# A change to a kernel

A Trainium2 kernel in raw Bass. Each change is traced through the code before it is run; then its result is given, and at the end why.

## The inputs

From the reference program:

~~~python
D_MODEL = 1024
BATCH = 1
SEQ = 512
DEPTH = 1
D_SSM = 512
SSM_GROUP = 16
N_SSM_GROUPS = D_SSM // SSM_GROUP
SSM_STATE = 64
D_ATTN = 512
HEAD_DIM = 64
N_HEADS = D_ATTN // HEAD_DIM
D_MIX = D_SSM + D_ATTN
D_IN = D_SSM + 3 * D_ATTN
MOBA_BLOCK = 256
MOBA_TOPK = 3
Q_CHUNK = 32
N_BUCKETS = 32
MAX_DISTANCE = 128
N_MEM = 256
X_HEADS = 4
X_HEAD_DIM = 128
D_X = X_HEADS * X_HEAD_DIM
D_FF = 2816
CONV_W = 3
EPS = 1e-6
NEG = -1e30
kernel_name = 'hybrid_s5_moba_memxattn_convffn'
~~~

The reference program's inputs, by name, type and shape:

~~~text
x: float32 [1, 512, 1024]
mem: float32 [1, 256, 1024]
norm_mix: float32 [1, 1024]
w_in: float32 [1, 1024, 2048]
attn_qn: float32 [1, 64]
attn_kn: float32 [1, 64]
ssm_lam_re: float32 [1, 32, 64]
ssm_lam_im: float32 [1, 32, 64]
ssm_log_step: float32 [1, 32]
ssm_b_re: float32 [1, 32, 64, 16]
ssm_b_im: float32 [1, 32, 64, 16]
ssm_c_re: float32 [1, 32, 16, 64]
ssm_c_im: float32 [1, 32, 16, 64]
ssm_d: float32 [1, 512]
ssm_w_glu: float32 [1, 512, 512]
ssm_b_glu: float32 [1, 512]
gnorm_ssm: float32 [1, 512]
gnorm_attn: float32 [1, 512]
w_out: float32 [1, 1024, 1024]
rel_bias: float32 [32, 8]
norm_xattn: float32 [1, 1024]
norm_mem: float32 [1, 1024]
x_wq: float32 [1, 1024, 512]
x_wkv: float32 [1, 1024, 1024]
x_wo: float32 [1, 512, 1024]
x_qn: float32 [1, 128]
x_kn: float32 [1, 128]
norm_ffn: float32 [1, 1024]
ffn_w_up: float32 [1, 1024, 5632]
ffn_conv_w: float32 [1, 3, 1, 5632]
ffn_conv_b: float32 [1, 5632]
ffn_w_down: float32 [1, 2816, 1024]
~~~

## The kernel

This version passes the check below. Parts that the changes do not touch are left out, as marked.

~~~python
import math
from contextlib import ExitStack
import numpy as np
import concourse.bass as bass
from concourse import mybir
T = 512
TT = T // 128
D = 1024
KD = D // 128
DS = 512
G, CG, NS = 32, 16, 64
GP = G // 2
H, HD = 8, 64
M = 256
MT = M // 128
# ... lines 16 to 18 left out
EPS = 1e-6
NEG = -1e30
NB, MAXD = 32, 128
L = 8
NC = T // L
QG = 8
NQ = G // QG
# ... lines 26 to 30 left out
COL = {}
_at = 0
for _n, _k in GAINS:
    COL[_n] = _at
# ... lines 35 to 52 stand in the diff
TURN3 = 2 * math.pi - TURN1 - TURN2
TOP = 3.141592
def bucket_table():
    t = np.zeros((NB + 1, 384), np.float32)
# ... lines 57 to 68 left out
def layer(nc, A, out):
# ... lines 70 to 76 left out
    with ctx:
        def sb(name, shape, dt=f32):
            return ctx.enter_context(nc.sbuf_tensor(name, shape, dt))
        def sem(name):
            return ctx.enter_context(nc.semaphore(name))
        wring = sb("wring", [128, 4, 2, 1024], f32r)
        xs = sb("xs", [128, 2, KD, T], f32r)
# ... lines 84 to 86 left out
        ones = sb("ones", [128, 1])
        lsrow = sb("lsrow", [GP, 2])
        relb = sb("relb", [NB + 1, H])
        gcol = sb("gcol", [128, NG])
# ... lines 91 to 103 left out
        def region(at, *dims):
            n = int(np.prod(dims))
            v = F[:, at:at + n]
            if len(dims) == 1:
                return v
            names = "abcd"[:len(dims)]
            return v.rearrange(f"p ({' '.join(names)}) -> p {' '.join(names)}",
                               **{k: d for k, d in zip(names, dims)})
# ... lines 112 to 114 left out
        R0 = 4096
        ca = region(R0, 2, 2, QP * (L + 1) * CG)
        kt = region(R0 + 3328, QG, 128)
        toep = region(R0 + 4352, QG, 128)
        ub = region(R0 + 5376, G, NC)
        craw = region(R0 + 5376, 2, 4, 128)
        zb = region(R0 + 7424, 2, QP, NC)
        dtmp = region(R0 + 7936, 4, QP, NC)
        ptmp = region(R0 + 8960, 2, 576)
        yb = region(R0 + 10112, 512)
        bmat = region(R0 + 10112, 2, GP, CG)
        yst = region(R0 + 10624, 512)
        cmat = region(R0 + 11136, 3, GP, CG)
        bb = region(R0 + 11904, 2, GP, CG)
        pbuf = region(R0, 2, 512)
        ptb = region(R0 + 1024, 2, 512)
# ... lines 131 to 141 stand in the diff
        prow = region(R0 + 8320, 3, 128)[0:GP]
        qk = region(R1 + 2048, TT, 512)
        sg = region(R1 + 2048, 4, 512)
        gffn = region(0, D)
        xbc = qk[:, 2, :]
        x3row = region(R1 + 4096, 2, D)
        vrow = region(R1 + 4096, TT, 512)
        mrow = region(R1 + 4096, 2048)
        R2 = R1 + 6144
        w1p = [region(at, 2, 512) for at in (R0 + 2304, R2 + 2048, R2 + 3072, R0 + 2304)]
        turn_at = [region(at, GP, NC) for at in (R0 + 1152, R2)]
        qT = region(R2, 4, T)
        qz = [qT, qz_odd]
        kT = region(R2 + 2048, 4, T)
        head_sq = {"q": qz_odd, "k": kT}
        xr = region(R2, TT, D)
        cv = region(R2, 4, T)
# ... lines 159 to 169 left out
        t_in = [sem(f"t_in{q}") for q in range(NQ)]
        sy_out = [sem(f"sy_out{q}") for q in range(NQ)]
        y_in = [sem(f"y_in{q}") for q in range(NQ)]
# ... lines 173 to 179 left out
        hi_done, lo_done = sem("hi_done"), sem("lo_done")
        unit_used = sem("unit_used")
        bank_full = [sem(f"bank_full{i}") for i in range(8)]
        bank_free = [sem(f"bank_free{i}") for i in range(8)]
# ... lines 184 to 190 stand in the diff
        stp_ready, sa_ready, mag_ready = sem("stp_ready"), sem("sa_ready"), sem("mag_ready")
        ang_ready, sin_ready = sem("ang_ready"), sem("sin_ready")
        den_ready, turn_ready, ph_ready = sem("den_ready"), sem("turn_ready"), sem("ph_ready")
        w1p_ready, ca_ready = sem("w1p_ready"), sem("ca_ready")
        ab_ready, pw_ready = sem("ab_ready"), sem("pw_ready")
        mem_ready, zz_ready = sem("mem_ready"), sem("zz_ready")
        gelu_ready, glu_in, hb_ready = sem("gelu_ready"), sem("glu_in"), sem("hb_ready")
        y2_ready, ysq_ready, ysum_ready = sem("y2_ready"), sem("ysq_ready"), sem("ysum_ready")
        ym_ready = sem("ym_ready")
# ... lines 200 to 204 left out
        def use(bank, name):
            uses[name] = (bank, fills[bank])
            fills[bank] += 1
        def plan():
# ... lines 209 to 213 left out
            use(6, "cr"); use(7, "cm"); use(4, "xb"); use(5, "par"); use(6, "relb")
            for m in range(4):
                use(m, f"u{m}")
            def four(pre):
                for i in range(4):
                    use(6 + i % 2, f"{pre}{i}")
            for p in "qkv":
                for t in range(TT):
                    use(t, f"{p}{t}")
            for q in range(NQ):
                use(4, f"w1r{q}"); use(5, f"w1i{q}"); use(6, f"ka{q}"); use(7, f"kb{q}")
                use(4, f"vr{q}"); use(5, f"vi{q}")
                if q > 0:
                    four(("qt", "m", "kt")[q - 1])
                use(6, f"ye{q}"); use(7, f"yo{q}")
            for s in range(TT * H):
                use(3 + s % 2, f"sc{s}"); use(6, f"pt{s}")
# ... lines 231 to 238 stand in the diff
                    use((2 * t + half) % 3, f"g{t}{half}")
            for t in range(TT):
                for half in range(2):
                    use((2 * t + half + 2) % 4, f"o{t}{half}")
                    use(4 + (2 * t + half) % 4, f"x2{t}{half}")
            for t in range(TT):
                use(t % 3, f"qx{t}"); use(min(t, 2), f"qxt{t}")
            for s in range(TT * XH):
                use(3 + s % 3, f"xs{s}"); use(6, f"xp{s}")
            for t in range(TT):
                use(7, f"xpv{t}"); use(XO_BANK[t], f"xo{t}")
                for half in range(2):
                    use(W_BANK[2 * t + half], f"w{t}{half}")
            for t in range(TT):
                for half in range(2):
                    use(4 + (2 * t + half) % 4, f"x3{t}{half}")
            for j in range(2 * FT):
                use(j % 4, f"f{j}")
            for b in range(8):
# ... lines 258 to 264 stand in the diff
        def wait_unit(eng, u, r=0):
            if u in DONE:
                bank, n = uses[DONE[u]]
                eng.wait_ge(bank_full[bank], r + (n + 1))
            else:
                eng.wait_ge(unit_used, r * 4 + sum(v not in DONE for v in range(u + 1)))
# ... lines 271 to 275 left out
        def filled(ins, name):
            ins.then_inc(bank_full[uses[name][0]], 1)
        def read(eng, name, r=0):
            bank, n = uses[name]
            eng.wait_ge(bank_full[bank], r + (n + 1))
            return pb[bank]
        def drained(ins, name):
            ins.then_inc(bank_free[uses[name][0]], 1)
        def after_drain(eng, name, r=0):
            bank, n = uses[name]
            eng.wait_ge(bank_free[bank], r + (n + 1))
# ... lines 287 to 291 left out
        def pt_evac(eng, copy, s):
# ... lines 293 to 295 left out
            drained(copy(ptb[:, s % 2, 0:n], read(eng, f"pt{s}")[:, 0:n]), f"pt{s}")
        def xp_evac(eng, copy, s):
            if s >= 2:
                wait_values(eng, s - 2, XH, "xpv", TT * (H - 1))
            drained(copy(ptb[:, s % 2, 0:M], read(eng, f"xp{s}")[:, 0:M]), f"xp{s}")
        def to_tokens(a):
            return a.rearrange("p (k i) -> p i k", i=L)
        w_in = A["w_in"][0].rearrange("(k p) n -> p k n", p=128)
        w_kv = A["x_wkv"][0].rearrange("(k p) n -> p k n", p=128)
# ... lines 305 to 310 left out
        def chunk_src(c, r=0):
            u = 2 * c
            if u < U_Q:
                return w_in[:, :, 256 * c:256 * c + 256]
# ... lines 315 to 328 stand in the diff
            if u < U_XO:
                j = (u - U_XQ) // 2
                return w_xq[:, 4 * j:4 * j + 4, :]
            if u < U_UP:
                p = (u - U_XO) // 2
                return w_xo[:, :, 512 * p:512 * p + 512]
            if u < U_DOWN:
                i, p = (u - U_UP) // 4, (u - U_UP) // 2 % 2
                return w_up[:, :, bass.ds(r * 256 + (DF * p + 256 * i), 256)]
            return w_dn[:, bass.ds(r * 4 + (u - U_DOWN), 2), :]
# ... lines 339 to 345 stand in the diff
            return 2, 512
        def raw_unit(u):
            r = raw[:, u // 2 % 2, :]
            a, b = unit_dims(u)
            if b in (128, 256) or U_OUT <= u < U_XQ:
# ... lines 351 to 369 left out
        def split_hi(act, u, r=0):
            if u == 0:
                act.wait_ge(first_in, 16)
            else:
                act.wait_ge(raw_in[u // 2 % 2], r * 16 + 16 * (u // 4 + 1))
            if u >= 4:
                wait_unit(act, u - 4, r)
            g = unit_gain(u)
            if g is None:
                ins = nc.scalar.activation(w_unit(u, 0), raw_unit(u), ACT.Copy)
            else:
                for k in range(2):
                    ins = nc.scalar.activation(w_unit(u, 0)[:, k, :], raw_unit(u)[:, k, :], ACT.Copy,
                                               scale=gcol[:, g + k:g + k + 1])
            ins.then_inc(hi_done, 1)
        def split_lo(dve, u, r=0):
            dve.wait_ge(hi_done, r * 4 + (u + 1))
            g = unit_gain(u)
            if g is None:
                ins = nc.vector.tensor_tensor(w_unit(u, 1), raw_unit(u), w_unit(u, 0).bitcast(f32), ALU.subtract)
            else:
                for k in range(2):
                    ins = nc.vector.scalar_tensor_tensor(
                        out=w_unit(u, 1)[:, k, :], in0=raw_unit(u)[:, k, :], scalar=gcol[:, g + k:g + k + 1],
                        in1=w_unit(u, 0)[:, k, :].bitcast(f32), op0=ALU.mult, op1=ALU.subtract)
            ins.then_inc(lo_done, 1)
        def split_next(eng, split, i, j):
            if isinstance(i, int) and i == FT // 2 - 1:
                split(eng, U_DOWN + j)
            else:
                split(eng, U_UP + 4 + j, i)
# ... lines 401 to 404 left out
        EV = [("x", TT, D), ("mem", MT, D), ("q", TT * H, HD), ("k", TT * H, HD), ("ss", TT, DS),
              ("mk", MT * XH, XD), ("ya", TT, DS), ("x2", TT, D)]
        EV += [(f"qx{t}", XH, XD) for t in range(TT)] + [(f"x3{t}", 1, D) for t in range(TT)]
        EVN = {n: i for i, (n, _, _) in enumerate(EV)}
        EVC, at = {}, 0
        for n, k, _ in EV:
            EVC[n] = at
            at += k
        sq = sb("sq", [128, at])
        ms = sb("ms", [128, at])
        rs = sb("rs", [128, at])
        rt = sb("rt", [128, 2, 32])
# ... lines 417 to 423 stand in the diff
        n_sq = [0]
        def row_square(act, event, t, row):
            if n_sq[0] > 0:
# ... lines 427 to 429 left out
            to = {"x": junk, "me": junk, "ya": junk_ya}.get(event[0:2], junk_late)
            nc.scalar.activation(to[:, 0:row.shape[1]], row, ACT.Square, accum_out=sq[:, c:c + 1])\
# ... lines 432 to 434 left out
        def _(sync):
# ... lines 436 to 476 left out
            def u_read(groups, done):
                v = scr_u.rearrange("(g c) i k -> i c g k", c=CG)
                for d in range(L):
                    sync.dma_start(ub[d * CG:(d + 1) * CG, groups, :], v[L - 1 - d][:, groups, :]).then_inc(done, 16)
# ... lines 481 to 509 left out
            sync.wait_ge(su_out, 16 * (NQ - 1))
# ... lines 511 to 518 left out
            after_drain(sync, f"vi{NQ - 1}")
# ... lines 520 to 527 left out
            sync.wait_ge(zz_ready, NQ)
# ... lines 529 to 549 left out
        def _(pool):
            n_step = [0]
            def link(ins):
                n_step[0] += 1
                ins.then_inc(pool_step, 1)
                pool.wait_ge(pool_step, n_step[0])
# ... lines 556 to 579 left out
            def ts(o, a, s1, s2, o1, o2):
                return nc.gpsimd.tensor_scalar(o, a, s1, s2, o1, o2)
# ... lines 582 to 592 left out
            ts(c(7), c(7), TOP, -TOP, ALU.min, ALU.max).then_inc(ang_ready, 1)
# ... lines 594 to 618 left out
            def pow_event(i):
                name, w, _ = EV[i]
                pool.wait_ge(ms_ready, i + 1)
                nc.gpsimd.tensor_tensor(ev(rs, name), ev(ms, name), mhalf[:, 0:w], ALU.pow).then_inc(pow_ready, 1)
            pow_event(EVN["x"])
            pool.wait_ge(pow_ready, 1)
# ... lines 625 to 639 left out
            def ca_table(q):
# ... lines 641 to 657 left out
                nc.gpsimd.tensor_tensor(o[1], t1, t2, ALU.subtract).then_inc(ca_ready, 1)
# ... lines 659 to 661 left out
            pow_event(EVN["mem"])
# ... lines 663 to 670 left out
            read(pool, "w1i0")
            w1p_table(3)
            ca_table(3)
            pow_event(EVN["k"])
# ... lines 675 to 682 stand in the diff
                if name == "ss":
                    for n in (1, 2):
# ... lines 685 to 693 stand in the diff
            n_step = [0]
            def link(ins):
                n_step[0] += 1
                ins.then_inc(act_step, 1)
                act.wait_ge(act_step, n_step[0])
            def A_(o, i, f, **k):
                return nc.scalar.activation(o, i, f, **k)
            def inv_root(name):
                act.wait_ge(ms_ready, EVN[name] + 1)
                w = EV[EVN[name]][1]
                link(A_(rt[:, 0, 0:w], ev(ms, name), ACT.Ln))
                A_(ev(rs, name), rt[:, 0, 0:w], ACT.Exp, scale=-0.5).then_inc(rs_ready, 1)
            def x_half_hi(half, ds):
                for d in ds:
                    p = read(act, f"x{'ac'[half]}{d // 2}")
                    A_(xs[:, 0, d, half * 256:half * 256 + 256], p[:, d % 2 * 256:d % 2 * 256 + 256], ACT.Copy,
                       scale=nmix[:, d:d + 1]).then_inc(act_hi, 1)
# ... lines 711 to 719 left out
            A_(sp[:, 2, :], lam[:, 2 * GP:3 * GP], ACT.Exp).then_inc(stp_ready, 1)
# ... lines 721 to 725 left out
            A_(sp[:, 6, :], sp[:, 3, :], ACT.Exp, scale=float(L)).then_inc(mag_ready, 1)
            act.wait_ge(ang_ready, 1)
            A_(sp[:, 8, :], sp[:, 7, :], ACT.Sin)
            A_(sp[:, 10, :], sp[:, 7, :], ACT.Sin, scale=0.5).then_inc(sin_ready, 1)
            x_half_hi(1, HIGH)
            split_hi(act, 2)
            split_hi(act, 3)
# ... lines 733 to 735 left out
            split_hi(act, U_Q)
            for i, name in enumerate(("cr", "cm")):
                p = read(act, name)
                for half in range(2):
                    rows = slice(half * NS, (half + 1) * NS)
                    src = p[rows, :].rearrange("p (a b c) -> p a b c", b=2, c=CG)[:, :, half, :]
                    ins = A_(cmat[rows, i], src, ACT.Copy)
                    if i == 0:
                        ins = A_(cmat[rows, 2], src, ACT.Copy, scale=-1.0)
                drained(ins, name)
            act.wait_ge(mem_in, 16 * MT)
# ... lines 747 to 752 stand in the diff
            act.wait_ge(gq_zero, 1)
            after_drain(act, "par")
            for b in range(2):
                rows = slice(b * HD, (b + 1) * HD)
                c = COL["attn_qn"]
                A_(gq[rows, b:b + 1], gcol[rows, c:c + 1], ACT.Copy, scale=HD ** -0.5).then_inc(gq_ready, 1)
            p = read(act, "relb")
            drained(A_(yst[0:H, 0:384], p[0:H, 0:384], ACT.Copy), "relb")
            def evac(name, dst, src=lambda p: p[:, :]):
                drained(A_(dst, src(read(act, name)), ACT.Copy), name)
# ... lines 763 to 767 left out
            def kernels_in(q):
                if q >= 1:
                    act.wait_ge(t_in[q - 1], 16 * L)
# ... lines 771 to 773 left out
            def y_out(q):
                if q >= 1:
                    act.wait_ge(sy_out[q - 1], 16)
                for b, n in enumerate("eo"):
                    drained(A_(yb.rearrange("p (a b k) -> p a b k", b=2, k=NC)[:, :, b, :],
                               read(act, f"y{n}{q}")[:, 0:QP * NC].rearrange("p (a k) -> p a k", a=QP), ACT.Copy),
                            f"y{n}{q}")
            def rows(name, dst, tiles=range(TT)):
                for t in tiles:
                    c = EVC["x"] + t
                    p = read(act, f"{name}{t}")
                    ins = A_(dst[:, t, :], p[:, :], ACT.Copy, scale=rs[:, c:c + 1])
                    if name in head_sq:
                        ins = A_(head_sq[name][:, t, :], p[:, :], ACT.Square, scale=rs[:, c:c + 1])
                    drained(ins, f"{name}{t}")
            def m_hi(i):
                p = read(act, f"m{i}")
                for j in range(2):
                    c = COL["norm_mem"] + 2 * i + j
                    A_(bs[:, 0, i * 512 + j * M:i * 512 + (j + 1) * M], p[:, j * M:(j + 1) * M], ACT.Copy,
                       scale=gcol[:, c:c + 1]).then_inc(act_hi, 1)
            def qt_evac(t):
                p = read(act, f"qt{t}")[:, :].rearrange("p (a b) -> p a b", a=4)
                at = slice(t * 128, (t + 1) * 128)
                A_(qz[0][:, :, at], p, ACT.Copy, scale=gq[:, 0:1])
                drained(A_(qz[1][:, :, at], p, ACT.Copy, scale=gq[:, 1:2]), f"qt{t}")
            def kt_evac(t):
                c = COL["attn_kn"]
                drained(A_(kT[:, :, t * 128:(t + 1) * 128], read(act, f"kt{t}")[:, :].rearrange("p (a b) -> p a b", a=4),
# ... lines 803 to 809 stand in the diff
            split_hi(act, 7)
            act.wait_ge(turn_ready, 1)
            A_(ph[:, 1], turn_at[1], ACT.Sin, scale=-2 * math.pi)
            A_(ph[:, 0], turn_at[0], ACT.Sin, scale=-2 * math.pi, bias=quart[:, 0:1]).then_inc(ph_ready, 1)
            kernels_in(0)
            load_chunk(act, 5)
            split_hi(act, 8)
            split_hi(act, 9)
            after_drain(act, "u3")
            rows("q", qk)
            split_hi(act, 10)
            inv_root("q")
            split_hi(act, 11)
# ... lines 823 to 861 left out
            def mem_rows(name, dst, t):
                c = EVC["mem"] + t
                drained(A_(dst[:, t, :], read(act, f"{name}{t}")[:, :], ACT.Copy, scale=rs[:, c:c + 1]), f"{name}{t}")
            def tile_hi(name, dst):
                A_(dst, read(act, name)[:, :].rearrange("p (a n) -> p a n", a=4), ACT.Copy).then_inc(act_hi, 1)
# ... lines 867 to 871 left out
            def probabilities(s):
# ... lines 873 to 877 left out
                drained(A_(pbuf[:, s % 2, 0:n], p[:, 0:n], ACT.Exp, scale=-1.0, bias=nmx[:, s:s + 1],
# ... lines 879 to 882 left out
            for t in range(MT):
                mem_rows("mk", mkrow, t)
            for s in range(TT * H):
                if s % 2 == 1:
                    pt_evac(act, lambda o, i: A_(o, i, ACT.Copy), s - 1)
                if s + 1 < TT * H:
# ... lines 889 to 902 stand in the diff
                        act.wait_ge(hb_ready, 1)
                    drained(A_(sg[:, m, :], read(act, f"z{m}")[:, :], ACT.Tanh, scale=0.5, bias=hbglu[:, m:m + 1]), f"z{m}")
                if s in YA_AT:
                    ya_square(YA_AT.index(s))
                if s - 1 in YA_AT:
                    ya_hi(YA_AT.index(s - 1))
                if s - 4 in GLU_AT:
# ... lines 910 to 919 stand in the diff
            def x_hi(name, t):
                for half in range(2):
                    tile_hi(f"{name}{t}{half}", xs[:, 0, 4 * half:4 * half + 4, t * 128:(t + 1) * 128])
# ... lines 923 to 925 left out
            for t in range(TT):
                if t == TT - 1:
                    split_hi(act, U_XQ)
                    split_hi(act, U_XQ + 1)
                    split_hi(act, U_XQ + 2)
# ... lines 931 to 933 left out
            split_hi(act, U_XQ + 3)
            x_hi("x2", TT - 1)
            act.wait_ge(x2r_ready, 1)
            def qx_rows(t):
                c = EVC["x2"] + t
                drained(A_(qk[:, t, :], read(act, f"qx{t}")[:, :], ACT.Copy, scale=rs[:, c:c + 1]), f"qx{t}")
# ... lines 940 to 943 left out
            def x_probabilities(s):
# ... lines 945 to 948 left out
                drained(A_(pbuf[:, s % 2, 0:M], p[:, 0:M], ACT.Exp, bias=nmx[:, 32 + s:33 + s],
# ... lines 950 to 976 left out
            def up_round(i, first=False, split=None):
                for j in range(4):
# ... lines 979 to 982 left out
                    A_(cv[:, j, :], p[:, :], ACT.Identity, scale=tap, bias=shift).then_inc(conv_ready, 1)
                    split_next(act, split_hi, i, j)
                    if j < 2:
                        after_drain(act, f"f{j}", i)
                        A_(cv[:, j, :], cv[:, j, :], ACT.Silu).then_inc(gate_ready, 1)
            def down_hi(n, r=0):
                act.wait_ge(hff_ready, r * 4 + (n + 1))
                if n >= 4:
                    wait_unit(act, U_DOWN + n - 4, r)
                A_(bs[:, 0, n % 4 * 512:n % 4 * 512 + 512], hff_flat[:, bass.ds(r * (4 * T) + n * T, T)], ACT.Copy)\
                    .then_inc(act_hi, 1)
# ... lines 994 to 1007 left out
        def _(dve):
            n_step, n_hi = [0], [0]
            def link(ins):
                n_step[0] += 1
                ins.then_inc(dve_step, 1)
                dve.wait_ge(dve_step, n_step[0])
            V = nc.vector
            def tt(o, a, b, op):
                return V.tensor_tensor(o, a, b, op)
            def ts(o, a, s1, s2, o1, o2):
                return V.tensor_scalar(o, a, s1, s2, o1, o2)
            def stt(o, a, s1, b, o1, o2):
                return V.scalar_tensor_tensor(out=o, in0=a, scalar=s1, in1=b, op0=o1, op1=o2)
            def lo_of(src, hi, lo, g=1.0):
                n_hi[0] += 1
# ... lines 1023 to 1030 stand in the diff
                    dve.wait_ge(rs_ready, 1)
                else:
                    dve.wait_ge(pow_ready, EVN[name] + (EVN[name] < EVN["q"]))
                r, t = ev(rs, name), rt[:, 1, 0:w]
                link(tt(t, r, r, ALU.mult))
                link(tt(t, t, ev(ms, name), ALU.mult))
                link(ts(t, t, -0.5, 1.5, ALU.mult, ALU.add))
                last = tt(r, r, t, ALU.mult)
# ... lines 1039 to 1062 left out
            V.memset(ones[:, :], 1.0).then_inc(ones_ok, 1)
# ... lines 1064 to 1067 left out
            V.memset(relb[NB:NB + 1, :], NEG).then_inc(relb_ok, 1)
            p = read(dve, "nmix")
            drained(V.tensor_copy(nmix[:, :], p[:, 0:KD]), "nmix")
            after_drain(dve, "nmix")
            c = lambda i: sp[:, i, :]
            def x_half_lo(half, ds):
                for d in ds:
                    at = slice(half * 256, half * 256 + 256)
                    p = read(dve, f"x{'ac'[half]}{d // 2}")
                    if d % 2 == 0:
                        dve.wait_ge(act_hi, n_hi[0] + 2)
                    ins = lo_of(p[:, d % 2 * 256:d % 2 * 256 + 256], xs[:, 0, d, at], xs[:, 1, d, at],
                                nmix[:, d:d + 1])
                    if d % 2 == 1:
                        drained(ins, f"x{'ac'[half]}{d // 2}")
# ... lines 1083 to 1092 left out
            def turns(step):
# ... lines 1094 to 1102 left out
                if step == 3:
                    link(ts(tb, tb, 0.4999999, -0.4999999, ALU.min, ALU.max))
                    stt(ta, tb, -1.0, tb, ALU.mult, ALU.max).then_inc(turn_ready, 1)
# ... lines 1106 to 1111 left out
            drained(V.tensor_copy(lam[:, :], p[:, 0:3 * GP]), "lam")
            after_drain(dve, "lam")
            V.tensor_scalar_min(c(11), lam[:, 0:GP], -1e-4).then_inc(lre_ready, 1)
# ... lines 1115 to 1122 left out
            V.reciprocal(c(12), c(12)).then_inc(den_ready, 1)
# ... lines 1124 to 1126 left out
            for m in (1, 2, 4):
# ... lines 1128 to 1131 left out
                tt(t[1], a[1], b[1], ALU.mult)
                tt(t[2], a[0], b[1], ALU.mult)
                link(tt(t[3], a[1], b[0], ALU.mult))
                tt(pw[:, 0, :, m + 1:2 * m + 1], t[0], t[1], ALU.subtract)
                last = tt(pw[:, 1, :, m + 1:2 * m + 1], t[2], t[3], ALU.add)
# ... lines 1137 to 1144 left out
            split_lo(dve, 3)
            dve.wait_ge(pw_ready, 1)
            turns(0)
            turns(1)
# ... lines 1149 to 1157 stand in the diff
                drained(tt(uT[:, m, :].rearrange("p (i k) -> p i k", i=L), by_step(p[:, :]), by_step(xbc), ALU.mult),
                        f"u{m}")
            u_evac(0)
            u_evac(1)
            u_evac(2)
            split_lo(dve, 5)
            u_evac(3)
            turns(2)
            split_lo(dve, 6)
            turns(3)
            split_lo(dve, 7)
            def m_lo(i):
                p = read(dve, f"m{i}")
                dve.wait_ge(act_hi, n_hi[0] + 2)
                for j in range(2):
                    cc = COL["norm_mem"] + 2 * i + j
                    at = slice(i * 512 + j * M, i * 512 + (j + 1) * M)
                    ins = lo_of(p[:, j * M:(j + 1) * M], bs[:, 0, at], bs[:, 1, at], gcol[:, cc:cc + 1])
                drained(ins, f"m{i}")
            def scan(q):
# ... lines 1178 to 1203 left out
                drained(tt(zb[:, 0], r1, dtmp[:, 2], ALU.subtract), f"vr{q}")
                drained(tt(zb[:, 1], i1, dtmp[:, 3], ALU.add), f"vi{q}")
            def skip_in(q):
                dve.wait_ge(y_in[q], 16 * QG)
                g = gcol[:, COL["ssm_d"] + q:COL["ssm_d"] + q + 1]
                stt(uT[:, q, :], uT[:, q, :], g, yst, ALU.mult, ALU.add).then_inc(zz_ready, 1)
            def transposed(pre, dst, gain, scale, tiles=range(TT)):
                for t in tiles:
                    p = read(dve, f"{pre}{t}")
                    drained(ts(dst[:, :, t * 128:(t + 1) * 128], p[:, :].rearrange("p (a b) -> p a b", a=4),
                               gcol[:, COL[gain]:COL[gain] + 1], scale, ALU.mult, ALU.mult), f"{pre}{t}")
            scan(0)
            split_lo(dve, 8)
            split_lo(dve, 9)
            head_event("q", qk, range(TT), H, "q")
            split_lo(dve, 10)
# ... lines 1220 to 1222 left out
            V.tensor_scalar_mul(hbglu[:, :], gcol[:, b:b + 4], 0.5).then_inc(hb_ready, 1)
            split_lo(dve, 11)
            root("mem", mem_ready)
            scan(1)
            split_lo(dve, 12)
            split_lo(dve, 13)
            skip_in(0)
            head_event("k", qk, (0, 1), H, "k", False)
# ... lines 1231 to 1239 stand in the diff
            split_lo(dve, 17)
            split_lo(dve, 18)
            scan(3)
            V.memset(bias[:, :, 0:256], 0.0).then_inc(far_zero, 1)
            split_lo(dve, 19)
            skip_in(2)
            split_lo(dve, 20)
            dve.wait_ge(far_zero, 1)
            dve.wait_ge(bias_in, 16)
            def normalise(bank, l0, heads, width, t):
                p = read(dve, bank)
                link(V.reciprocal(rl[:, 0:heads], lsum[:, l0:l0 + heads]))
                drained(tt(yrow[:, t, :].rearrange("p (h n) -> p h n", h=heads),
# ... lines 1253 to 1255 left out
            def tile_lo(name, hi, lo, last=True):
                ins = lo_of(read(dve, name)[:, :].rearrange("p (a n) -> p a n", a=4), hi, lo)
                drained(ins, name)
# ... lines 1259 to 1261 left out
            def residual(name, t, half, factor=1.0):
                o = hres[:, t, half * 512:(half + 1) * 512]
                drained(stt(o, read(dve, name)[:, :], factor, o, ALU.mult, ALU.add), name)
            def g_residual(n):
                residual(f"g{n // 2}{n % 2}", n // 2, n % 2, rs[:, EVC["ss"] + n // 2:EVC["ss"] + n // 2 + 1])
            def logits(s):
                h, n = s % H, (s // H + 1) * 128
                p = read(dve, f"sc{s}")
                V.tensor_tensor_reduce(out=p[:, 0:n], in0=p[:, 0:n], in1=bias[:, h, 512 - n:512], scale=-1.0,
                                       scalar=3.0e38, op0=ALU.add, op1=ALU.min,
                                       accum_out=nmx[:, s:s + 1]).then_inc(logit_ready, 1)
            logits(0)
            split_lo(dve, 21)
            for s in range(TT * H):
                if s + 1 < TT * H:
                    logits(s + 1)
                if s in (9, 17, 25):
                    qd = (s - 9) // 8
# ... lines 1280 to 1286 stand in the diff
                    head_event("mk", mkrow, [t], XH, "mk", t == MT - 1)
                if s == MK_ROWS_AT + 3:
                    head_rows("mk", mkrow, range(MT), XH, XD)
# ... lines 1290 to 1305 stand in the diff
                    after_drain(dve, "ss")
                    mean_sq("ss")
                if s == SS_AT + 2:
                    root("ss")
                    dve.wait_ge(h_in, 16 * TT)
                if s in G_ADD_AT:
                    g_residual(G_ADD_AT.index(s))
# ... lines 1313 to 1319 stand in the diff
            for n in range(len(G_ADD_AT), 2 * TT):
                g_residual(n)
            ya_lo(TT - 1)
            dve.wait_ge(sq_done, TT + MT + TT)
            mean_sq("ya")
            root("ya")
            def x_lo(name, t):
                for half in range(2):
                    at = (slice(4 * half, 4 * half + 4), slice(t * 128, (t + 1) * 128))
                    tile_lo(f"{name}{t}{half}", xs[:, 0, at[0], at[1]], xs[:, 1, at[0], at[1]])
# ... lines 1330 to 1343 left out
            dve.wait_ge(sq_done, TT + MT + TT + TT)
# ... lines 1345 to 1360 left out
            def x3_mean(t):
                dve.wait_ge(sq_done, 3 * TT + MT + t + 1)
                mean_sq(f"x3{t}")
            def x3_rows(t):
# ... lines 1365 to 1368 left out
                stt(x3row[:, t % 2, :], hres[:, t, :], rs[:, c:c + 1], gffn, ALU.mult, ALU.mult).then_inc(xn_ready, 1)
# ... lines 1370 to 1423 left out
            def up_round(i):
                for j in range(4):
# ... lines 1426 to 1429 left out
                    stt(o[:, 1:], p[:, 0:T - 1], tap[1], o[:, 1:], ALU.mult, ALU.add).then_inc(dve_step, 1)
                    dve.wait_ge(dve_step, i * 4 + (before_up + j + 1))
                    drained(stt(o[:, 2:], p[:, 0:T - 2], tap[0], o[:, 2:], ALU.mult, ALU.add), f"f{j}")
# ... lines 1433 to 1439 left out
            def down_lo(n, r=0):
                at = slice(n % 4 * 512, n % 4 * 512 + 512)
                dve.wait_ge(act_hi, r * 4 + (before_down + n + 1))
# ... lines 1443 to 1456 left out
            for b in range(8):
                t, half = b // 2, b % 2
                o = hres[:, t, half * 512:(half + 1) * 512]
                tt(o, o, read(dve, f"d{b}")[:, :], ALU.add).then_inc(res_ready, 1)
        @block.tensor
        def _(pe):
            def mm(o, l, r, start=True, stop=True):
                return nc.tensor.matmul(o, l, r, start=start, stop=stop)
            def tr(o, i):
                return nc.tensor.transpose(o, i, ident[0:i.shape[0], 0:i.shape[0]])
            def used(ins, u):
                if u in DONE:
                    filled(ins, DONE[u])
                else:
                    ins.then_inc(unit_used, 1)
# ... lines 1472 to 1482 left out
            def rows_tile(u, u0, units, act_tile, t, tiles, name):
                j = u - u0
                if t == 0:
                    pe.wait_ge(lo_done, u + 1)
                p = fill(pe, name) if j == 0 else pb[uses[name][0]]
                for k in range(2):
                    kk = 2 * j + k
                    last = mm3(p[:, :], act_tile(0, kk, t), act_tile(1, kk, t), w_unit(u, 0)[:, k, :],
                               w_unit(u, 1)[:, k, :], kk == 0, kk == 2 * units - 1)
                if j == units - 1:
                    filled(last, name)
                elif t == tiles - 1:
                    last.then_inc(unit_used, 1)
            x_tile = lambda part, k, t: xs[:, part, k, t * 128:(t + 1) * 128]
            m_tile = lambda part, k, t: bs[:, part, k * M + t * 128:k * M + (t + 1) * 128]
            o_tile = lambda part, k, t: bs[:, part, k * 512 + t * 128:k * 512 + (t + 1) * 128]
            def proj_tile(u, u0, pre, t):
                rows_tile(u, u0, 4, x_tile, t, TT, f"{pre}{t}")
            def proj(u, u0, pre):
                for t in range(TT):
                    proj_tile(u, u0, pre, t)
# ... lines 1504 to 1511 stand in the diff
                half, name = t // 2, f"x{'ac'[t // 2]}"
                for d in range(KD):
                    p = pb[4 * half + d // 2]
# ... lines 1515 to 1551 left out
            def token_factors(name, event):
                p = fill(pe, name)
                for t in range(TT):
                    cc = EVC[event] + t
# ... lines 1556 to 1578 left out
            def m_transposes(i):
                if i == 0:
                    pe.wait_ge(mem_in, 16 * MT)
# ... lines 1582 to 1605 left out
            def states_in(q):
                pe.wait_ge(u_in if q else u0_in, 16 * L)
# ... lines 1608 to 1617 left out
            def outputs(q, a):
                if a == 0:
                    pe.wait_ge(t_in[q], 16 * L)
# ... lines 1621 to 1711 left out
            def glu_half(m, half):
                u, at = U_GLU + m // 2, slice(m % 2 * 128, m % 2 * 128 + 128)
                pe.wait_ge(lo_done, u + 1)
                p = pb[uses[f"z{m}"][0]] if half else fill(pe, f"z{m}")
                for k in (2 * half, 2 * half + 1):
                    last = mm3(p[:, :], w_unit(u, 0)[:, k, at], w_unit(u, 1)[:, k, at], xs[:, 0, 4 + k, :],
                               xs[:, 1, 4 + k, :], k == 0, k == 3)
                if half == 1:
                    filled(last, f"z{m}")
            def piece(t, u, j, half, units, act_tile, name):
# ... lines 1722 to 1725 left out
                    kk = 2 * j + k
                    last = mm3(p[:, :], act_tile(0, kk, t), act_tile(1, kk, t), w_unit(u, 0)[:, k, :],
                               w_unit(u, 1)[:, k, :], kk == 0, kk == 2 * units - 1)
                if j == units - 1:
# ... lines 1730 to 1738 stand in the diff
            def tile_transposes(name, src):
                p = fill(pe, name)
                for a in range(4):
                    last = tr(p[:, a * 128:(a + 1) * 128], src[:, a * 128:(a + 1) * 128])
# ... lines 1743 to 1756 left out
            for s in range(TT * H):
                if s in MV_AT:
                    mv_tile(MV_AT.index(s))
                for half in range(2):
                    if s - half in GLU_AT:
# ... lines 1762 to 1770 stand in the diff
                if s >= 1:
                    values(s - 1, H, HD, "pt", "pv", (s - 1) // H + 1, vrow)
                if s in YA_AT:
                    ya_transposes(YA_AT.index(s))
                if s == SS_AT:
                    pe.wait_ge(ones_ok, 1)
# ... lines 1777 to 1783 stand in the diff
                    i = KX_AT.index(s)
                    p = fill(pe, f"kx{i}")
                    for h in range(2):
                        for t in range(MT):
# ... lines 1788 to 1791 left out
            def out_piece(t, i):
                piece(t, U_OA + i, i // 2, i % 2, 2, lambda part, k, t: x_tile(part, 4 + k, t), lambda t, half: f"o{t}{half}")
            def xq_piece(t, i):
                piece(t, U_XQ + i, i, 0, 4, x_tile, lambda t, half: f"qx{t}")
            def xo_piece(t, i):
                piece(t, U_XO + i, i % 2, i // 2, 2, o_tile, lambda t, half: f"w{t}{half}")
# ... lines 1798 to 1839 left out
            after_drain(pe, "mv1")
# ... lines 1841 to 1895 left out
            with pe.Fori(1, FT // 2) as i:
                for j in range(4):
                    pe.wait_ge(lo_done, i * 4 + (U_UP + j + 1))
# ... lines 1899 to 1952 left out
~~~

## The check

Each version is built for the chip and then run in the instruction-level simulator with its race detector on. The run must end, and the outputs must be finite and agree with the reference within bounds. A version can fail by a data race, a semaphore race, a deadlock, NaN or inf, wrong values, a read of memory that it has not written, or a refusal by the build. The simulator fills memory that was never written with NaN and refuses most reads of bytes that still belong to an earlier tile.

## Change 1, to the kernel above

~~~diff
--- before.py
+++ after.py
@@ -35,18 +35,18 @@
     _at += _k
 NG = _at
 U_SSM, U_Q, U_K, U_V, U_MK, U_MV = 0, 4, 8, 12, 16, 20
-U_GLU, U_MVB, U_OUT, U_XQ, U_XO, U_UP, U_DOWN = 22, 24, 26, 34, 38, 42, 86
+U_GLU, U_OUT, U_XQ, U_XO, U_UP, U_DOWN = 24, 26, 34, 38, 42, 86
 U_OA = U_OUT + 4
 U_END = U_DOWN + FT
-MV_AT = [0, 1, 2, 3, 5, 7, 17, 18]
-GLU_AT = [9, 11, 13, 15]
-SS_AT, MK_ROWS_AT, KX_AT = 21, 24, [29, 30]
-SOUT_AT = [19, 20, 21, 22, 23, 24, 25, 25, 26, 27, 28, 28, 29, 30, 31, 31]
-SOUT_ORDER = [(0, 1, 2, 3), (0, 2, 1, 3), (0, 2, 1, 3), (0, 1, 2, 3)]
-G_ADD_AT = [23, 24, 25, 26, 28, 29]
+MV_AT = [0, 1, 2, 3, 4, 5, 6, 7]
+GLU_AT = [8, 10, 12, 14]
+SS_AT, MK_ROWS_AT, KX_AT = 20, 24, [29, 30]
+SOUT_AT = [(16, 0, 0), (17, 0, 1), (18, 1, 0), (20, 0, 2), (21, 0, 3), (22, 1, 2), (23, 1, 1), (24, 1, 3), (25, 2, 0),
+           (26, 2, 2), (27, 2, 1), (27, 2, 3), (28, 3, 0), (29, 3, 1), (30, 3, 2), (31, 3, 3)]
+G_ADD_AT = [22, 23, 24, 25, 27, 28, 31]
 XO_AT = [4, 5, 6, 8]
-SPLIT_AT = {0: 22, 1: 23, 3: 24, 5: 25, 13: 26, 17: 27, 18: 28, 19: 29, 30: 30, 31: 31}
-YA_AT = [17, 23, 28]
+SPLIT_AT = {0: 22, 1: 23, 2: 24, 4: 25, 8: 26, 9: 27, 13: 28, 16: 29, 29: 30, 30: 31, 31: 32}
+YA_AT = [16, 22, 27]
 MAGIC = 12582912.0
 TURN1 = 6.28125
 TURN2 = round((2 * math.pi - TURN1) * 2 ** 22) / 2 ** 22
@@ -131,11 +131,12 @@
         yrow = region(R0 + 2048, TT, 512)
         mkrow = region(R0 + 4096, MT, 512)
         kxT = region(R0 + 5120, XH, M)
-        xv = region(R0 + 6144, MT, 512)
         hres = region(R0 + 7808, TT, D)
         hff_flat = region(0, FT * T)
         R1 = R0 + 12416
         uT = region(R1, NQ, T)
+        xv = region(R1, MT, 512)
+        yT = region(R0 + 5376, NQ, T)
         grow = region(R0 + 7936, 128)[0:NG]
         nrow = region(R0 + 8832, 128)[0:KD]
         crow = region(R0 + 8064, 2, 128)[0:88]
@@ -184,7 +185,7 @@
         act_hi, act_lo = sem("act_hi"), sem("act_lo")
         sq_done = sem("sq_done")
         ms_ready = sem("ms_ready")
-        rs_ready, pow_ready = sem("rs_ready"), sem("pow_ready")
+        rs_ready, pow_ready, xbc_ready = sem("rs_ready"), sem("pow_ready"), sem("xbc_ready")
         xn_ready = sem("xn_ready")
         xr_ready, x2r_ready = sem("xr_ready"), sem("x2r_ready")
         nrow_in, lre_ready = sem("nrow_in"), sem("lre_ready")
@@ -231,8 +232,8 @@
             for t in range(TT):
                 use(7, f"pv{t}")
             use(0, "mk0"); use(1, "mk1"); use(0, "mv0"); use(1, "mv1")
-            use(2, "z0"); use(5, "z1"); use(2, "z2"); use(5, "z3")
-            use(2, "ya0"); use(5, "ss"); use(5, "ya1"); use(5, "ya2"); use(6, "ya3")
+            use(2, "z0"); use(0, "z1"); use(1, "z2"); use(2, "z3")
+            use(5, "ya0"); use(5, "ss"); use(5, "ya1"); use(5, "ya2"); use(6, "ya3")
             use(5, "kx0"); use(5, "kx1")
             for t in range(TT):
                 for half in range(2):
@@ -258,7 +259,7 @@
                 use(b, f"d{b}")
         plan()
         DONE = {m: f"u{m}" for m in range(4)}
-        DONE.update({U_Q + 3: "q3", U_K + 3: "k3", U_V + 3: "v3", U_MK + 3: "mk1", U_MVB + 1: "mv1",
+        DONE.update({U_Q + 3: "q3", U_K + 3: "k3", U_V + 3: "v3", U_MK + 3: "mk1", U_MV + 3: "mv1",
                      U_GLU: "z1", U_GLU + 1: "z3", U_OUT + 2: "g30", U_OUT + 3: "g31",
                      U_OA + 2: "o30", U_OA + 3: "o31", U_XQ + 3: "qx3", U_XO + 1: "w30", U_XO + 3: "w31"})
         DONE.update({U_UP + j: f"f{j}" for j in range(2 * FT)})
@@ -315,14 +316,11 @@
             if u < U_MK:
                 p, j = (u - U_Q) // 4, (u - U_Q) // 2 % 2
                 return w_in[:, 4 * j:4 * j + 4, DS * (p + 1):DS * (p + 2)]
-            if u < U_MV:
-                j = (u - U_MK) // 2
-                return w_kv[:, 4 * j:4 * j + 4, 0:512]
-            if U_GLU <= u < U_MVB:
+            if u < U_GLU:
+                p, j = (u - U_MK) // 4, (u - U_MK) // 2 % 2
+                return w_kv[:, 4 * j:4 * j + 4, 512 * p:512 * p + 512]
+            if u < U_OUT:
                 return w_glu
-            if u < U_OUT:
-                j = (u - U_MV) // 4
-                return w_kv[:, 4 * j:4 * j + 4, 512:1024]
             if u < U_XQ:
                 j = (u - U_OUT) // 2
                 return w_out[:, 2 * j:2 * j + 2, :]
@@ -339,7 +337,7 @@
         def unit_dims(u):
             if u < U_Q or U_UP <= u < U_DOWN:
                 return 8, 128
-            if U_GLU <= u < U_MVB:
+            if U_GLU <= u < U_OUT:
                 return 4, 256
             if u >= U_DOWN:
                 return 1, 1024
@@ -417,7 +415,7 @@
         def ev(t, name):
             return t[:, EVC[name]:EVC[name] + EV[EVN[name]][1]]
         junk = qk[:, 0:2, :].rearrange("p a b -> p (a b)")
-        junk_ya, junk_late = region(R0 + 11904, 512), region(R1, 1024)
+        junk_ya, junk_late = region(R0 + 11904, 512), region(R1 + 1024, 1024)
         sqr_late = region(R0 + 7168, 512)
         mhalf = sb("mhalf", [128, 32])
         hbglu = sb("hbglu", [128, 4])
@@ -675,8 +673,8 @@
             after_drain(pool, "v3")
             for q in range(NQ):
                 pool.wait_ge(gelu_ready, q + 1)
-                link(nc.gpsimd.tensor_copy(xs[:, 0, 4 + q, :], uT[:, q, :]))
-                nc.gpsimd.tensor_tensor(xs[:, 1, 4 + q, :], uT[:, q, :], xs[:, 0, 4 + q, :].bitcast(f32), ALU.subtract)\
+                link(nc.gpsimd.tensor_copy(xs[:, 0, 4 + q, :], yT[:, q, :]))
+                nc.gpsimd.tensor_tensor(xs[:, 1, 4 + q, :], yT[:, q, :], xs[:, 0, 4 + q, :].bitcast(f32), ALU.subtract)\
                     .then_inc(glu_in, 1)
             for i in range(EVN["ss"], len(EV)):
                 name, w, _ = EV[i]
@@ -685,9 +683,7 @@
                         pool.wait_ge(ysq_ready, n + 1)
                         link(nc.gpsimd.tensor_tensor(sg[:, 0, :], sg[:, 0, :], sg[:, n, :], ALU.add))
                     pool.wait_ge(ysq_ready, 4)
-                    nc.gpsimd.tensor_tensor(to_tokens(sg[:, 1, :]), sg[:, 0, :].rearrange("p (i k) -> p i k", i=L),
-                                            sg[:, 3, :].rearrange("p (i k) -> p i k", i=L), ALU.add)\
-                        .then_inc(ysum_ready, 1)
+                    nc.gpsimd.tensor_tensor(sg[:, 0, :], sg[:, 0, :], sg[:, 3, :], ALU.add).then_inc(ysum_ready, 1)
                 pow_event(i)
         @block.scalar
         def _(act):
@@ -747,6 +743,7 @@
             for t in range(MT):
                 row_square(act, "mem", t, memr[:, t, :])
             split_hi(act, U_Q + 1)
+            A_(xbc, read(act, "xb")[:, :], ACT.Copy).then_inc(xbc_ready, 1)
             p = read(act, "par")
             A_(gcol[:, :], p[:, 0:NG], ACT.Copy)
             drained(A_(ccol[:, :, :], p[:, 64:64 + 176].rearrange("p (a b) -> p a b", a=4), ACT.Copy), "par")
@@ -803,7 +800,8 @@
                            ACT.Copy, scale=gcol[:, c:c + 1]), f"kt{t}")
             def gelu(q):
                 act.wait_ge(zz_ready, q + 1)
-                A_(uT[:, q, :], uT[:, q, :], ACT.Gelu_apprx_tanh).then_inc(gelu_ready, 1)
+                A_(to_tokens(yT[:, q, :]), uT[:, q, :].rearrange("p (i k) -> p i k", i=L), ACT.Gelu_apprx_tanh)\
+                    .then_inc(gelu_ready, 1)
             split_hi(act, 6)
             weights_in(0)
             load_chunk(act, 4)
@@ -889,14 +887,14 @@
                     probabilities(s + 1)
                 if s in SPLIT_AT:
                     split_hi(act, SPLIT_AT[s])
-                if s == 6:
+                if s == 5:
                     gelu(3)
                 if s - 1 in KX_AT:
                     i = KX_AT.index(s - 1)
                     drained(A_(kxT[:, 2 * i:2 * i + 2, :].rearrange("p h m -> p (h m)"), read(act, f"kx{i}")[:, :],
                                ACT.Copy, scale=gcol[:, COL["x_kn"]:COL["x_kn"] + 1]), f"kx{i}")
-                if s - 1 in MV_AT[6:]:
-                    mem_rows("mv", xv, s - 1 - MV_AT[6])
+                if s - 2 in MV_AT[6:]:
+                    mem_rows("mv", xv, s - 2 - MV_AT[6])
                 if s - 2 in GLU_AT:
                     m = GLU_AT.index(s - 2)
                     if m == 0:
@@ -910,10 +908,8 @@
                     c = GLU_AT.index(s - 4)
                     act.wait_ge(y2_ready, c + 1)
                     g = COL["gnorm_ssm"] + c
-                    A_(to_tokens(xs[:, 0, c, :]), uT[:, c, :].rearrange("p (i k) -> p i k", i=L),
-                       ACT.Copy, scale=gcol[:, g:g + 1]).then_inc(act_hi, 1)
-                    A_(sg[:, c, :], uT[:, c, :], ACT.Square).then_inc(ysq_ready, 1)
-            split_hi(act, U_OA + 2)
+                    A_(xs[:, 0, c, :], yT[:, c, :], ACT.Copy, scale=gcol[:, g:g + 1]).then_inc(act_hi, 1)
+                    A_(sg[:, c, :], yT[:, c, :], ACT.Square).then_inc(ysq_ready, 1)
             ya_square(TT - 1)
             split_hi(act, U_OA + 3)
             ya_hi(TT - 1)
@@ -1023,8 +1019,8 @@
                 dve.wait_ge(act_hi, n_hi[0])
                 return stt(lo, src, g, hi.bitcast(f32), ALU.mult, ALU.subtract)
             def mean_sq(name):
-                n = EV[EVN[name]][2]
-                ts(ev(ms, name), ev(sq, name), 1.0 / n, EPS, ALU.mult, ALU.add).then_inc(ms_ready, 1)
+                n, eps = EV[EVN[name]][2], 4 * EPS if name == "ss" else EPS
+                ts(ev(ms, name), ev(sq, name), 1.0 / n, eps, ALU.mult, ALU.add).then_inc(ms_ready, 1)
             def root(name, ready=None):
                 w = EV[EVN[name]][1]
                 if name == "q":
@@ -1149,9 +1145,7 @@
             split_lo(dve, U_Q)
             dve.wait_ge(sq_done, TT + MT)
             mean_sq("mem")
-            p = read(dve, "xb")
-            drained(V.tensor_copy(xbc, p[:, :]), "xb")
-            after_drain(dve, "xb")
+            dve.wait_ge(xbc_ready, 1)
             by_step = lambda a: a.rearrange("p (k i) -> p i k", i=L)
             def u_evac(m):
                 p = read(dve, f"u{m}")
@@ -1231,9 +1225,9 @@
             split_lo(dve, 14)
             head_event("k", qk, (2, 3), H, "k")
             scan(2)
-            split_lo(dve, 15)
             for i in range(4):
                 m_lo(i)
+            split_lo(dve, 15)
             split_lo(dve, 16)
             head_rows("k", qk, range(TT), H, HD)
             skip_in(1)
@@ -1280,7 +1274,7 @@
                     normalise(f"pv{qd}", H * qd, H, HD, qd)
                 if s >= 2 and s % 2 == 0:
                     pt_evac(dve, V.tensor_copy, s - 1)
-                if s == 6:
+                if s == 5:
                     skip_in(3)
                 if s in (MK_ROWS_AT, MK_ROWS_AT + 1):
                     t = s - MK_ROWS_AT
@@ -1290,16 +1284,13 @@
                 if s - 5 in GLU_AT:
                     cc = GLU_AT.index(s - 5)
                     g = gcol[:, COL["gnorm_ssm"] + cc:COL["gnorm_ssm"] + cc + 1]
-                    ins = lo_of(uT[:, cc, :].rearrange("p (i k) -> p i k", i=L), to_tokens(xs[:, 0, cc, :]),
-                                to_tokens(xs[:, 1, cc, :]), g)
-                    ins.then_inc(ym_ready, 1)
+                    lo_of(yT[:, cc, :], xs[:, 0, cc, :], xs[:, 1, cc, :], g).then_inc(ym_ready, 1)
                 if s - 1 in YA_AT:
                     ya_lo(YA_AT.index(s - 1))
                 if s - 3 in GLU_AT:
                     m = GLU_AT.index(s - 3)
                     after_drain(dve, f"z{m}")
-                    link(ts(sg[:, m, :], sg[:, m, :], 0.5, 0.5, ALU.mult, ALU.add))
-                    tt(uT[:, m, :], uT[:, m, :], sg[:, m, :], ALU.mult).then_inc(y2_ready, 1)
+                    stt(yT[:, m, :], sg[:, m, :], 1.0, yT[:, m, :], ALU.add, ALU.mult).then_inc(y2_ready, 1)
                 if s == SS_AT + 1:
                     p = read(dve, "ss")
                     drained(V.tensor_copy(ev(sq, "ss"), p[:, 0:TT]), "ss")
@@ -1313,7 +1304,6 @@
                 if s - 1 in SPLIT_AT:
                     split_lo(dve, SPLIT_AT[s - 1])
             pt_evac(dve, V.tensor_copy, TT * H - 1)
-            split_lo(dve, U_OA + 1)
             normalise(f"pv{TT - 1}", H * (TT - 1), H, HD, TT - 1)
             split_lo(dve, U_OA + 2)
             split_lo(dve, U_OA + 3)
@@ -1504,8 +1494,7 @@
             def mk_tile(n):
                 rows_tile(U_MK + n // MT, U_MK, 4, m_tile, n % MT, MT, f"mk{n % MT}")
             def mv_tile(n):
-                u0 = U_MV if n < 2 * MT else U_MVB - 2
-                rows_tile(u0 + n // MT, u0, 4, m_tile, n % MT, MT, f"mv{n % MT}")
+                rows_tile(U_MV + n // MT, U_MV, 4, m_tile, n % MT, MT, f"mv{n % MT}")
             pe.wait_ge(ident_ok, 1)
             def x_transposes(t):
                 pe.wait_ge(x_in[t], 16)
@@ -1730,9 +1719,7 @@
                     filled(last, name(t, half))
                 elif t == TT - 1:
                     last.then_inc(unit_used, 1)
-            def sout_piece(n):
-                t = n // 4
-                i = SOUT_ORDER[t][n % 4]
+            def sout_piece(t, i):
                 if t == 0:
                     pe.wait_ge(ym_ready, 4 if i >= 2 else 2)
                 piece(t, U_OUT + i, i // 2, i % 2, 2, x_tile, lambda t, half: f"g{t}{half}")
@@ -1762,9 +1749,9 @@
                         if s == GLU_AT[0]:
                             pe.wait_ge(glu_in, NQ)
                         glu_half(GLU_AT.index(s - half), half)
-                for n in range(4 * TT):
-                    if SOUT_AT[n] == s:
-                        sout_piece(n)
+                for at, t, i in SOUT_AT:
+                    if at == s:
+                        sout_piece(t, i)
                 prob_transposes("pt", "sc", s, s // H + 1)
                 if s + 2 < TT * H:
                     scores(s + 2)
@@ -1777,7 +1764,7 @@
                     pe.wait_ge(ysum_ready, 1)
                     p = fill(pe, "ss")
                     for t in range(TT):
-                        last = mm(p[:, t:t + 1], sg[:, 1, t * 128:(t + 1) * 128], ones[:, 0:1])
+                        last = mm(p[:, t:t + 1], sg[:, 0, t * 128:(t + 1) * 128], ones[:, 0:1])
                     filled(last, "ss")
                 if s in KX_AT:
                     pe.wait_ge(xn_ready, NMK)
~~~

### Trace

1. Hunks in order.
- Constants: U_GLU is 24, U_MVB goes; MV_AT, GLU_AT, SS_AT, SOUT_AT, G_ADD_AT, SPLIT_AT and YA_AT are rescheduled.
- Regions: xv moves to R1; yT is new at R0+5376.
- Semaphore xbc_ready is new.
- plan(): z1, z2, z3 move to banks 0, 1, 2; ya0 moves to bank 5.
- DONE, chunk_src, unit_dims follow the new unit numbers.
- junk_late moves to R1+1024.
- Pool: glu operands come from yT; the ss sum stays in sg[:, 0].
- ACT: copies bank 4 "xb" to xbc; gelu writes yT in token order; gelu(3) at s==5; mv rows at s-2; gate operands from yT; one split_hi after the loop goes.
- DVE: eps 4x for ss; the xb copy and its drain go and a wait on xbc_ready comes; unit 15's lo moves after m_lo; skip_in(3) at s==5; the gate becomes one stt; one split_lo goes.
- PE: mv_tile, sout_piece, SOUT_AT loop, ss matmul source.

2. Unit numbering. U_MV = 20, so mv uses units 20 to 23 and GLU 24, 25. chunk_src for u=20: p=(20-16)//4=1, j=0, giving columns 512:1024; u=22 gives j=1. For u=16, p=0. unit_dims gives 4 x 256 for 24 and 25 only. DONE[23]="mv1". These agree.

3. Do splits cover every unit once? ACT: keys 0,1,2,4,8,9,13,16,29,30,31 give 22 to 32, then `split_hi(act, U_OA + 3)` gives 33. DVE runs `split_lo(dve, SPLIT_AT[s - 1])`: s=31 handles key 30, unit 31; key 31 would need s=32. Then U_OA+2=32 and U_OA+3=33 follow the loop. No gap and no double.

4. Do PE's demands come after them? mv_tile(4) at s=4 wants unit 22, lo at DVE s=1; mv_tile(6) at s=6 wants 23, lo at s=2. glu_half(0) at s=8 wants 24, lo at s=3. glu index 2 at s=12 wants 25, lo at s=5. (16,0,0) wants unit 26, lo at s=9.

5. Banks 0 to 2 in the GLU stretch. mv0 is drained by ACT at s=8 (s-2=6), mv1 at s=9. z1 fills bank 0 at s=10, z2 bank 1 at s=12, z3 bank 2 at s=14. ACT reads z0 at s=10, so bank 2 is free before. The use order mv0, z1 and mv1, z2 matches issue order. g00 takes bank 0 at s=16, after z1's read at s=12.

6. Gate arithmetic. The old gate is 0.5*tanh+0.5. The new `stt(yT..., sg, 1.0, yT, ALU.add, ALU.mult)` gives (tanh+1)*y, twice the old. The mean square grows by 4 and eps is `4 * EPS if name == "ss"`, so rs is halved and the g residual `rs[:, EVC["ss"] + n // 2...]` restores the value. G_ADD_AT starts at 22, where root("ss") at SS_AT+2=22 stands earlier in the same iteration.

7. Token order. gelu writes to_tokens(yT) from step-ordered uT, both [p,8,64]. After that xs, sg and the ss matmul are all in token order, so dropping to_tokens in the ss sum is consistent. PE waits on `ysum_ready` before reading sg[:, 0]. The Pool add of sg[:,0] and sg[:,3] is exact in-place elementwise, and link precedes it.

8. Does yT overlap live data? yT spans R0+5376 to 7424, exactly ub's range (32*64=2048). yT[:, q] is 512 wide, as are 8 groups of ub, so gelu(q) lands on the groups of q only. It waits zz_ready q+1, which follows y_in[q], which stores results computed from those groups. kxT reaches 6144, over yT 0 and 1, but is first written at ACT s=30; the last yT[0] readers are at s=13, and kx transposes lie behind them. xv at R1 covers uT 0 and 1, written by ACT at s=8, behind gelu(1) and behind ACT's wait for pt0, which PE fills only after ACT's drain of sc0, issued after gelu(1); `junk_late` begins at R1+1024, past xv.

9. The xb bank. Before, DVE held `drained(V.tensor_copy(xbc, p[:, :]), "xb")`, and drained is `ins.then_inc(bank_free[uses[name][0]], 1)`, so bank_free[4] rose by one. Now ACT holds `A_(xbc, read(act, "xb")[:, :], ACT.Copy).then_inc(xbc_ready, 1)`. It raises xbc_ready alone. Does anything else add the missing count? The diff adds no drained call naming "xb", and the unchanged code cannot hold a second one without having overcounted bank 4 before. So bank_free[4] stays one short from here on.

10. Who notices? plan() gives `use(4, "xb")` and the next bank 4 user is `use(4, "w1r0")`. Let xb have index n in bank 4; w1r0 has n+1. Counts are cumulative: after_drain waits for `r + (n + 1)`. fill(pe, "w1r0") must find bank_free[4] at n+1, but the earlier drains give n. fill's body is left out; its use of the per-bank count is read off `use`, `drained` and `after_drain`, which share uses and fills. Each later bank 4 drain follows a bank 4 fill, so none can supply the count while PE is stopped.

11. Follow the stop. PE blocks in w1r0, so w1r0 and the matmuls behind it never run. PE queue order puts ka0, vr0 and the rest behind it. `scan(0)` on DVE, y_in, zz_ready, gelu and the attention loop wait in turn. ACT waits in `weights_in(0)` on a bank_full that PE never raises, and Pool waits on `ph_ready`, which ACT raises only behind that. Nothing breaks the ring.

12. The remaining xbc question: DVE `dve.wait_ge(xbc_ready, 1)` before u_evac does order the copy with its readers, so no race precedes. xbc is qk[:, 2]; junk is qk[:, 0:2], so row_square on "mem" leaves it alone. Moving split_lo 15 behind m_lo only shifts order: the m_lo reads depend on m_hi, and the printed lines show no need for unit 15 there, though ACT's lines 823 to 861 are left out.

13. Weighing. The schedule, scaling and region moves close. The lost increment of bank_free[4] is certain on every schedule and stops PE at the first fill of bank 4 after xb, long before any output. The forecast is a deadlock; the one reservation is that fill's body is not printed.

Verdict before the run: it deadlocks (chance of passing: 5 in 100).

### Result

The version deadlocked.

~~~text
DeadlockException: Deadlock detected!
simulate(): machine quiescent with 55 timeline(s) still parked — deadlock:
  core 0 I-115: parked on SemWait { wait: SyncWait { sync_type: semaphore, id: 165, ant_name: Some("bank_free6"), wait_mode: sem_ge_imm, wait_value: Some(4), wait_reg: None }, receive_overhead_ns: 0 }
  core 0 I-1735: parked on SemWait { wait: SyncWait { sync_type: semaphore, id: 148, ant_name: Some("hi_done"), wait_mode: sem_ge_imm, wait_value: Some(8), wait_reg: None }, receive_overhead_ns: 7 }
  core 0 I-3106: parked on SemWait { wait: SyncWait { sync_type: semaphore, id: 163, ant_name: Some("bank_free4"), wait_mode: sem_ge_imm, wait_value: Some(3), wait_reg: None }, receive_overhead_ns: 29 }
~~~

## Trying a fix

Steps 9 and 10 found this fault. `bank_free4` waiting for 3 fits PE's fill of `w1r0`, one count short because the ACT copy of `xb` is not `drained`. The `hi_done` 8 wait fits `split_lo(dve, 7)`; the `bank_free6` 4 wait is likely sync waiting for `ka0`.

~~~diff
--- before.py
+++ after.py
@@ -186,5 +186,5 @@
         sq_done = sem("sq_done")
         ms_ready = sem("ms_ready")
-        rs_ready, pow_ready, xbc_ready = sem("rs_ready"), sem("pow_ready"), sem("xbc_ready")
+        rs_ready, pow_ready = sem("rs_ready"), sem("pow_ready")
         xn_ready = sem("xn_ready")
         xr_ready, x2r_ready = sem("xr_ready"), sem("x2r_ready")
@@ -744,5 +744,5 @@
                 row_square(act, "mem", t, memr[:, t, :])
             split_hi(act, U_Q + 1)
-            A_(xbc, read(act, "xb")[:, :], ACT.Copy).then_inc(xbc_ready, 1)
+            drained(A_(xbc, read(act, "xb")[:, :], ACT.Copy), "xb")
             p = read(act, "par")
             A_(gcol[:, :], p[:, 0:NG], ACT.Copy)
@@ -1146,5 +1146,5 @@
             dve.wait_ge(sq_done, TT + MT)
             mean_sq("mem")
-            dve.wait_ge(xbc_ready, 1)
+            after_drain(dve, "xb")
             by_step = lambda a: a.rearrange("p (k i) -> p i k", i=L)
             def u_evac(m):
~~~

The copy stays on ACT and its completion raises `bank_free[4]`, which releases PE at `w1r0`. The same count tells DVE that `xbc` is written, so `xbc_ready` is no longer needed. A later drain of bank 4 follows PE's wait for this one, so the count stays ordered. The remaining risk is a second fault in the rescheduled attention loop or in the moved regions, which the early stop would have hidden; the printed lines show none. Chance of passing: 85 in 100.

The patched version passed the check.

The passing run confirms that the missing drain of "xb" was the fault and that nothing behind it fails this check; the patched version was not run on a chip. The patch cures the fault. The copy stays on ACT, and DVE waits for the same completion as before, so only the separate semaphore is given up. That the `bank_free6` wait belongs to `ka0` was a guess at left-out lines, which the run leaves open.

## Why change 1 failed

The rule comes from the code: each fill of a bank is paid for by one drain of the use before it, whichever engine does the reading. A semaphore that only tells a consumer that the data has arrived does not pay it. Before the change, one DVE instruction did both, because the copy itself sat inside `drained`. A chip would hang too, since the Trainium skill's page on debugging hangs names unsatisfiable semaphore waits as a cause (not run).

The trace in hindsight. Step 9 decided it: ACT's copy "raises xbc_ready alone", leaving bank 4 one drain short. Step 10 carried that to `w1r0`.

Step 11 is too coarse where it lists "`scan(0)` on DVE" among the waits: by the printed order and the `hi_done` value of 8, DVE stops earlier, in `split_lo(dve, 7)`, and does not get there.

The recounts in steps 3, 4, 5 and 8 hold: eleven keys give units 22 to 32, and yT covers 2048 columns from R0+5376.

Step 10 rested on the unprinted body of `fill`, and step 11 on PE's unprinted order. The printed `bank_free4` wait of 3 and the passing run support the first. The failing run never reached the later schedule; the patched version ran through it and passed.

To carry over. When the instruction that evacuates a PSUM bank, or the semaphore that it raises, is changed, check that the bank's free count is still raised once for that use, because the next fill of the bank counts on it.
